# A change to a kernel

A Trainium2 kernel in raw Bass. Each change is traced through the code before it is run; then its result is given, and at the end why.

## The inputs

From the reference program:

~~~python
D_MODEL = 1024
BATCH = 1
SEQ = 256
DEPTH = 1
DEC_BATCH = 8
DEC_SEQ = 1
PAST_LEN = 2048
PAGE_SIZE = 128
POOL_WIDTH = 1024
POOL_WINDOWS = (2, 4, 8, 16)
POOL_GROUPS = len(POOL_WINDOWS)
POOL_GROUP_WIDTH = POOL_WIDTH // POOL_GROUPS
POOL_BUF = max(POOL_WINDOWS) - 1
RET_HEADS = 4
RET_QK_DIM = D_MODEL // RET_HEADS
RET_V_DIM = 2 * D_MODEL // RET_HEADS
RET_QK_WIDTH = RET_HEADS * RET_QK_DIM
RET_V_WIDTH = RET_HEADS * RET_V_DIM
RET_CHUNK = 128
ROPE_BASE = 10000.0
IN_SIZES = (POOL_WIDTH, RET_QK_WIDTH, RET_QK_WIDTH, RET_V_WIDTH, RET_V_WIDTH, D_MODEL, D_MODEL)
IN_WIDTH = sum(IN_SIZES)
IN_SPLITS = tuple(int(s) for s in np.cumsum(IN_SIZES)[:-1])
N_EXPERTS = 32
TOP_K = 4
D_EXPERT = D_MODEL
SWIGLU_LIMIT = 7.0
SWIGLU_ALPHA = 1.702
N_MOD = 6
EPS = 1e-6
kernel_name = "pool_retention_moe_adaln_decode_step"
_drawn_inputs = setup_inputs
def setup_inputs(seed: int = 0) -> dict:
    key = jax.random.key(seed)
    ks = jax.random.split(key, 24)
    f32 = jnp.float32
    D, E, F = D_MODEL, N_EXPERTS, D_EXPERT
    def nrm(k, shape, scale):
        return jax.random.normal(k, shape, f32) * scale
    return {
        "x_prompt": nrm(ks[0], (BATCH, SEQ, D), 1.0),
        "x_sample": nrm(ks[1], (DEC_BATCH, DEC_SEQ, D), 1.0),
        "c_prompt": nrm(ks[2], (BATCH, D), 1.0),
        "c_sample": nrm(ks[3], (DEC_BATCH, D), 1.0),
        "state_pool": nrm(ks[4], (DEPTH, DEC_BATCH, POOL_BUF, POOL_WIDTH), 1.0),
        "state_ret": nrm(ks[5], (DEPTH, DEC_BATCH, RET_HEADS, RET_QK_DIM, RET_V_DIM), 1.0),
        "w_ada": nrm(ks[6], (DEPTH, D, N_MOD * D), 0.5 * D ** -0.5),
        "b_ada": nrm(ks[7], (DEPTH, N_MOD * D), 0.02),
        "norm1_g": 1.0 + nrm(ks[8], (DEPTH, D), 0.1),
        "w_in": nrm(ks[9], (DEPTH, D, IN_WIDTH), D ** -0.5),
        "w_pool": nrm(ks[10], (DEPTH, POOL_GROUPS, POOL_GROUP_WIDTH, POOL_GROUP_WIDTH), POOL_GROUP_WIDTH ** -0.5),
        "pool_scale": 1.0 + nrm(ks[11], (DEPTH, POOL_WIDTH), 0.1),
        "w_up_pool": nrm(ks[12], (DEPTH, POOL_WIDTH, D), POOL_WIDTH ** -0.5),
        "w_up_ret": nrm(ks[13], (DEPTH, RET_V_WIDTH, D), RET_V_WIDTH ** -0.5),
        "w_out": nrm(ks[14], (DEPTH, D, D), D ** -0.5),
        "norm2_g": 1.0 + nrm(ks[15], (DEPTH, D), 0.1),
        "w_router": nrm(ks[16], (DEPTH, D, E), D ** -0.5),
        "b_router": nrm(ks[17], (DEPTH, E), 0.01),
        "w_expert_in": nrm(ks[18], (DEPTH, E, D, 2 * F), D ** -0.5),
        "b_expert_in": nrm(ks[19], (DEPTH, E, 2 * F), 0.01),
        "w_expert_out": nrm(ks[20], (DEPTH, E, F, D), F ** -0.5),
        "b_expert_out": nrm(ks[21], (DEPTH, E, D), 0.01),
        "final_norm_g": 1.0 + nrm(ks[22], (D,), 0.1),
    }
def setup_inputs(seed=0):
    import zlib
    import numpy as np
    out = dict(_drawn_inputs(seed))
    spreads = {}
    factors = {'pool_scale': 2.763, 'b_router': 7.716, 'b_expert_in': 29.991, 'b_expert_out': 36.611}
    for name, (base, spread) in spreads.items():
        noise = np.random.default_rng([zlib.crc32(name.encode()), seed]).standard_normal(out[name].shape)
        drawn = base * np.exp(spread * noise) if base else spread * noise
        out[name] = __import__('jax').numpy.asarray(drawn.astype(out[name].dtype))
    for name, factor in factors.items():
        out[name] = (out[name] * factor).astype(out[name].dtype)
    return out
~~~

## The kernel

This version passes the check below. Parts that the changes do not touch are left out, as marked.

~~~python
from contextlib import ExitStack
import numpy as np
import concourse.bass as bass
from concourse import mybir
F32 = mybir.dt.float32
F32R = mybir.dt.float32r
BF16 = mybir.dt.bfloat16
U32 = mybir.dt.uint32
I32 = mybir.dt.int32
ALU = mybir.AluOpType
ACT = mybir.ActivationFunctionType
AX = mybir.AxisListType.X
P = 128
D = 1024
KC = D // P
TP, TS = 256, 8
T = TP + TS
NB = 1 + TS
COL = 512
HEADS, QK, VD = 4, 256, 512
# ... lines 21 to 29 left out
GROUP = 32
ADA_CHUNKS = 12
ADA_FIRST = 4
ADA_TURNED = (7, 4, 7)
IN_BLOCKS = IN_W // COL
IN_ORDER = (0, 1, 4, 5, 2, 3, 6, 7, 8, 9, 10, 11, 12, 13, 14, 15, 16, 17)
PLAIN = 10
STATE_AT = [(11, 2), (11, 3)] + [(p, j) for p in range(12, 16) for j in range(3)] + [(16, 0), (16, 1)]
# ... lines 38 to 43 stand in the diff
EXT = PAD + TP
POOL_GW = D // len(WINDOWS)
SKIP = 4096.0
SLOTS = 32
SIDES = P // SLOTS
QUARTER = D // SIDES
OVERS = 8
ITEMS = E + T * TOPK // SLOTS
SLOT_STEPS = 2
DUES, BASES = 264, 384
ACC = 4
FED_OUT, FED_SAMPLES, FED_ROWS, FED_ALL = (2, 7, 10), (3, 8), 6, 11
BEGIN_AT = 24
SUM_ROWS, SUM_SAMPLES, SUM_ALL = 5, (2, 4, 6), 7
CHUNKS = 6
GAMMA = [float(np.exp(np.log(np.float32(1) - np.float32(2) ** np.float32(-5 - h)))) for h in range(HEADS)]
TILES = [(0, P), (P, P), (TP, TS)]
# ... lines 61 to 67 stand in the diff
    _at += _w
CONST_W = _at
EARLY_W = CONST["ones"][0] + P
def constant_table():
    t = np.zeros((P, CONST_W), np.float32)
    def put(name, a):
        a = np.asarray(a, np.float32).reshape(a.shape[0], -1)
        t[:a.shape[0], CONST[name][0]:CONST[name][0] + a.shape[1]] = a
# ... lines 76 to 78 left out
    put("cos", np.cos(ang))
    put("sin", np.sin(ang))
    lg = np.log(1.0 - 2.0 ** (-5.0 - np.arange(HEADS)))
    j, i = np.arange(P)[:, None], np.arange(TP)[None, :]
    put("decay", np.stack([np.where(i >= j, np.exp(g * np.maximum(i - j, 0)), 0.0) for g in lg], 1))
    put("kdecay", np.stack([np.exp(g * (TP - 1 - (np.arange(P) + P * a))) for a in range(2) for g in lg], 1))
    put("ident", np.eye(P))
    put("upper", np.triu(np.ones((P, P)), 1))
    put("ones", np.ones((P, P)))
# ... lines 88 to 90 left out
    put("cntinv", np.tile(np.stack([1.0 / np.minimum(w, np.arange(TP) + 1) for w in WINDOWS]).reshape(1, -1), (P, 1)))
# ... lines 92 to 100 left out
def trunk_kernel(nc, x_prompt, x_sample, c_prompt, c_sample, state_pool, state_ret, w_ada, b_ada, norm1_g, w_in,
                 w_pool, pool_scale, w_up_pool, w_up_ret, w_out, norm2_g, w_router, b_router, w_expert_in,
                 b_expert_in, w_expert_out, b_expert_out, final_norm_g, consts,
                 y_prompt, y_sample, new_pool_prompt, new_ret_prompt, new_pool_sample, new_ret_sample):
# ... lines 105 to 107 left out
    with ctx:
        top = [(nc.sbuf_base + 63) // 64 * 64]
        def at(name, shape, offset, dt=F32):
            return nc.alloc_sbuf_tensor_at(name, shape, dt, offset=offset)
        def size(shape, dt=F32):
            return (int(np.prod(shape[1:])) * (2 if dt == BF16 else 4) + 31) // 32 * 32
        def new(name, shape, dt=F32):
            t = at(name, shape, top[0], dt)
            top[0] += size(shape, dt)
            return t
        dead_at = top[0] + 4 * CONST["ones"][0]
# ... lines 119 to 125 left out
        sq_at = top[0]
# ... lines 127 to 129 left out
        dead_end = top[0]
        ring_at = top[0]
        ring = [new(f"ring{s}", [P, KC, COL]) for s in range(RING)]
        work = top[0]
        projT = new("projT", [P, NCH, T])
        h_at = top[0]
        hT = new("hT", [P, KC, T])
        v_at = top[0]
        vtok = new("vtok", [P, 3, HEADS * VD])
        misc = top[0]
        top[0] += 2 * 4096
        c_at = top[0]
        scoresT = new("scoresT", [P, 2, TP + P])
        s_stage_at = top[0]
        s_stage = new("s_stage", [P, 2, VD])
        q_mask = new("q_mask", [P, 2 * HEADS, TS, TS])
        assert top[0] <= nc.sbuf_usable_end, (top[0], nc.sbuf_usable_end)
        xtok = at("xtok", [P, 3, D], v_at)
        rows72 = at("rows72", [72, P], v_at + 12288)
        crow = at("crow", [NB, D], v_at + 12800)
        csil = at("csil", [NB, D], v_at + 16896)
        cT = at("cT", [P, KC, GROUP], c_at)
        gate_at = work + G0 * T * 4
        ext = at("ext", [P, KC, EXT], gate_at)
        sum2 = at("sum2", [P, KC, EXT], gate_at + size([P, KC, EXT]))
        sum4 = at("sum4", [P, 6, EXT], gate_at + 2 * size([P, KC, EXT]))
        spool = at("spool", [TS * BUF, D], gate_at + size([P, KC, EXT]))
        rot_a = at("rot_a", [P, HEADS, T], gate_at)
        rot_b = at("rot_b", [P, HEADS, T], gate_at + size([P, HEADS, T]))
        w_mix = at("w_mix", [P, KC, POOL_GW], gate_at + 16 * T * 4)
        extS = at("extS", [P, KC, TS, 16], gate_at + 23936)
        u_rows = at("u_rows", [BUF + TS, D], gate_at + 28032)
        v_split = at("v_split", [96, HEADS * VD], gate_at + 28 * T * 4, BF16)
        sel_split = at("sel_split", [96, TS * P], sq_at, BF16)
        v_half = at("v_half", [TS, D], gate_at + 25344, BF16)
        vslot = at("vslot", [P, KC, COL], v_at)
        o_rows = at("o_rows", [TS, HEADS * VD], v_at + 16384)
        o_rs = at("o_rs", [P, HEADS, T], v_at + 16384)
        mod_stage = [at("mod_stage0", [P, COL], work)] + [at(f"mod_stage{b}", [P, COL], s_stage_at + 2048 * (b - 1)) for b in (1, 2)]
        b_rows = [at(f"b_rows{b}", [P, COL], misc + 2048 * b) for b in range(2)]
        kdec = at("kdec", [P, 2, D], misc)
        o_sq = [at(f"o_sq{b}", [P, 4, T], misc + b * size([P, 4, T])) for b in range(2)]
        outer = at("outer", [P, 2, 2, VD], misc)
        mergedT = projT[:, K0:K0 + KC, :]
        top[0] = work
        moe_ring = list(ring) + [new(f"moe_ring{s}", [P, KC, COL]) for s in range(RING, CHUNKS)]
# ... lines 176 to 179 left out
        assert top[0] <= work + (G0 + 16) * T * 4
        top[0] = work + (G0 + 16) * T * 4
        xs = at("xs", [P, KC, T], top[0])
# ... lines 183 to 185 left out
        onehot = at("onehot", [P, 3, TOPK, E], top[0])
        act = new("act", [2 * SLOTS, COL])
        product = at("product", [P, 3, TOPK, E], top[0])
        glu_g = new("glu_g", [2 * SLOTS, COL])
        glu_l = new("glu_l", [2 * SLOTS, COL])
        glu_s = new("glu_s", [2 * SLOTS, COL])
        ostage = new("ostage", [SLOTS, D])
        assert top[0] <= h_at
        top[0] = h_at
        sh_first = new("sh_first", [TS, D])
        sh_sample = new("sh_sample", [TS, D])
        lin = at("lin", [2 * SLOTS, COL], h_at)
        assert top[0] <= v_at
        rows_at = top[0] = v_at
        rows = new("rows", [P, 3, D])
        assert top[0] <= v_at + 12544
        top[0] = v_at + 12544
# ... lines 203 to 211 left out
        assert top[0] <= v_at + 14848
        top[0] = v_at + 14848
# ... lines 214 to 218 left out
        slot_rows = new("slot_rows", [P, TP])
        slot_samples = new("slot_samples", [P, SIDES * TS])
        sample_sum = new("sample_sum", [SIDES * TS, QUARTER])
        slot_f = new("slot_f", [P, 1])
        zero_h = new("zero_h", [P, COL], BF16)
        gate_all = new("gate_all", [P, D])
        assert top[0] <= v_at + 27136
# ... lines 226 to 231 stand in the diff
        sw = new("sw", [NB, E])
        up_a = at("up_a", [P, T], top[0])
        up_b = at("up_b", [P, T], top[0] + size([P, T]))
        picked = new("picked", [P, 3, P])
        bias_sel = new("bias_sel", [96, SLOTS], BF16)
        slot_v = new("slot_v", [P, 3, E, 2])
        rankm = new("rankm", [P, 3, E])
# ... lines 239 to 246 left out
        wsum = new("wsum", [P, 3])
        rstd3 = new("rstd3", [P, 3])
        small = new("small", [P, 16])
        maskt = new("maskt", [P, 3, E])
        bias_out = new("bias_out", [96, SLOTS], BF16)
        upper_h = new("upper_h", [P, P], BF16)
        ones_h = new("ones_h", [P, P], BF16)
# ... lines 254 to 259 stand in the diff
        b_half = at("b_half", [96, D], work + G0 * T * 4 + size([96, D]), BF16)
        y_out = [at(f"y_out{t}", [P, D], ring_at + 4096 * t) for t in range(3)]
        y_in = [at(f"y_in{t}", [P, D], rows_at + 4096 * t) for t in range(2)]
        y_sq = [at(f"y_sq{t}", [P, D], ring_at + 12288 + 4096 * t) for t in range(3)]
        ps = ctx.enter_context(nc.psum_tensor("ps", [P, 8, 512], F32))
        def const(name, rows=P):
            a, w = CONST[name]
            return ct[0:rows, a:a + w]
        ident = const("ident")
        ones = const("ones")
# ... lines 270 to 277 left out
        def sem(name):
            return ctx.enter_context(nc.semaphore(name))
# ... lines 280 to 291 left out
        var_ready, std_ready = sem("var_ready"), sem("std_ready")
        ada_ready, ada_staged, ada_turned, mod_ready = sem("ada_ready"), sem("ada_staged"), sem("ada_turned"), sem("mod_ready")
        normed, h_ready = sem("normed"), sem("h_ready")
        in_ready = sem("in_ready")
        even_taken, odd_taken = sem("even_taken"), sem("odd_taken")
        pool_step, pool_done = sem("pool_step"), sem("pool_done")
        tail_turned, tail_copied, tail_stored = sem("tail_turned"), sem("tail_copied"), sem("tail_stored")
        v_turned, v_copied = sem("v_turned"), sem("v_copied")
        rotated, mask_ready = sem("rotated"), sem("mask_ready")
        k_turned, k_copied = sem("k_turned"), sem("k_copied")
# ... lines 302 to 307 stand in the diff
        o_squared, o_added, o_summed = sem("o_squared"), sem("o_added"), sem("o_summed")
        o_normed = sem("o_normed")
        pooled_s = sem("pooled_s")
        mix_ready, mix_taken = sem("mix_ready"), sem("mix_taken")
        up_ready, up_taken = sem("up_ready"), sem("up_taken")
        out_ready, x1_ready = sem("out_ready"), sem("x1_ready")
        dve_step = sem("dve_step")
        route_in, bias_in, mask_sum = sem("route_in"), sem("bias_in"), sem("mask_sum")
# ... lines 316 to 320 left out
        lt_ready, lt_turned, rstd3_ready = sem("lt_ready"), sem("lt_turned"), sem("rstd3_ready")
        rows_ready = sem("rows_ready")
# ... lines 323 to 347 left out
        def spot(i):
            half = slice(4 * (i % 2), 4 * (i % 2) + 4)
# ... lines 350 to 360 left out
        def _(sp):
            def columns(w, c):
                return w.rearrange("(k p) n -> p k n", p=P)[:, :, c * COL:(c + 1) * COL]
# ... lines 364 to 389 left out
            for i in range(shared + 2):
                fetch(i)
            sp.wait_ge(pool_done, 1)
            sp.wait_ge(pooled_s, 1)
            sp.dma_start(w_mix[:], w_pool[0].rearrange("g (c p) n -> p (g c) n", p=P)).then_inc(mix_in, 16)
            sp.wait_ge(in_ready, 4 * (ADA_CHUNKS - ADA_FIRST))
            for i in range(2):
# ... lines 397 to 403 stand in the diff
                fetch(shared - (ADA_CHUNKS - ADA_FIRST) + p)
            ret = [w_up_ret[0, r * D:(r + 1) * D] for r in range(2)]
            for i in range(2):
                sp.wait_ge(st_stored[i], 16 * 2 * TS // SPOTS)
            sp.wait_ge(so_done, TS - 1)
            up(ring[0][:], loaded[0], ret[0], 0)
            sp.wait_ge(in_ready, 4 * (IN_BLOCKS - 1))
# ... lines 411 to 425 left out
            def expert(e, j):
                if j < 4:
                    src = w_expert_in[0, e, 2 * P * j:2 * P * (j + 1)].rearrange("(p a) n -> p (a n)", a=2)
                else:
                    src = w_expert_out[0, e, COL * (j - 4):COL * (j - 3)].rearrange("(p a) n -> p (a n)", a=4)
                sp.dma_start(moe_ring[j][:].rearrange("p k n -> p (k n)"), src).then_inc(moe_loaded[j], 16)
            sp.wait_ge(up_ready, 3 * KC)
            sp.wait_ge(bias_split, 1)
            for j in (1, 2):
                expert(0, j)
            sp.wait_ge(up_taken, 2 * KC)
            for j in (3, 5):
                expert(0, j)
            sp.wait_ge(out_ready, 4)
# ... lines 440 to 445 stand in the diff
                for j in range(CHUNKS):
                    sp.wait_ge(chunk_used[j], due)
                    expert(e, j)
            for t, (t0, n) in enumerate(TILES):
                sp.wait_ge(y_ready, t + 1)
                dst = y_prompt[0, t0:t0 + n] if t < 2 else y_sample[:, 0]
                sp.dma_start(dst, y_out[t][0:n]).then_inc(y_stored, 16)
# ... lines 453 to 459 stand in the diff
        def _(pe):
            def turn(out, in_):
                return nc.tensor.transpose(out, in_, ident[0:in_.shape[0], 0:in_.shape[0]])
            pe.wait_ge(const_in, 16)
            pe.wait_ge(c_silu, 1)
            for k in range(KC):
                mm = turn(ps[:, 7, k * NB:(k + 1) * NB], csil[:, k * P:(k + 1) * P])
            mm.then_inc(c_turned, 1)
# ... lines 468 to 476 left out
            def sum_squares(base):
                for k in range(KC):
                    pe.wait_ge(sq_ready, base + k + 1)
                    nc.tensor.matmul(ps[:, 6, 0:T], ones, sq[:, k % 2, :], start=(k == 0), stop=(k == KC - 1)).then_inc(sq_summed, 1)
# ... lines 481 to 487 left out
            def ada_rows(at_load, n):
                pe.wait_ge(loaded[slot_of(at_load)], 16 * nth_of(at_load))
                chunk = ada_chunk(at_load, n)
                if n < ADA_FIRST:
                    for j in range(2):
                        k = 2 * n + j
                        for g in range(4):
                            mm = nc.tensor.matmul(ps[GROUP * g:GROUP * (g + 1), 4, :], cT[:, k, :], chunk[:, j, g * COL:(g + 1) * COL],
                                                  start=(k == 0), stop=(k == KC - 1))
                else:
                    k = n - ADA_FIRST
                    for half in range(2):
                        for g in range(4):
                            c = 4 * half + g
                            mm = nc.tensor.matmul(ps[GROUP * g:GROUP * (g + 1), 5 + half, :], cT[:, k, :], chunk[:, c * COL:(c + 1) * COL],
# ... lines 503 to 509 left out
            def tails_turned():
                pe.wait_ge(pool_done, 1)
# ... lines 512 to 515 left out
            def keys_turned():
                pe.wait_ge(rotated, 1)
                for g in range(4):
# ... lines 519 to 523 left out
                    for k in range(4):
                        mm = turn(ps[:, V_TURNED[g], k * P:(k + 1) * P], projT[:, K0 + 4 * hp + k, t * P:(t + 1) * P])
                    mm.then_inc(k_turned, 1)
            def values_turned(first, end):
                for g in range(first, end):
                    c4, t = g // 3, g % 3
                    t0, n = TILES[t]
                    pe.wait_ge(even_taken, 2 * (7 + c4))
                    pe.wait_ge(odd_taken, 2 * (7 + c4))
                    if g < 4:
                        pe.wait_ge(k_copied, 2 * g + 2)
                    elif g < 9:
                        pe.wait_ge(v_copied, g - 3)
                    elif g < 11:
                        pe.wait_ge(o_taken, g - 8)
                    else:
                        pe.wait_ge(state_taken, 1)
                    bank = V_TURNED[g % 4] if g < 9 else (5, 6, 4)[g - 9]
                    for k in range(4):
                        mm = turn(ps[0:n, bank, k * P:(k + 1) * P], projT[:, V0 + 4 * c4 + k, t0:t0 + n])
                    mm.then_inc(v_turned, 1)
            def scores(h):
                if h == 0:
                    pe.wait_ge(rotated, 2)
                    pe.wait_ge(v_copied, 6)
                else:
                    pe.wait_ge(score_taken, 2 * h)
                for t, cols, at0 in ((0, TP, 0), (1, P, TP)):
                    for c in range(2):
                        mm = nc.tensor.matmul(ps[:, 7, at0:at0 + cols], projT[:, K0 + 2 * h + c, t * P:(t + 1) * P],
                                              projT[:, Q0 + 2 * h + c, TP - cols:TP], start=(c == 0), stop=(c == 1))
                mm.then_inc(scored, 1)
            def retained(h, half):
                if half == 0:
                    pe.wait_ge(k_copied, 8)
                    pe.wait_ge(v_copied, 9 if h == 0 else 12)
                    pe.wait_ge(score_taken, 2 * (h + 1))
                elif h == 0:
                    pe.wait_ge(v_copied, 12)
                for c in (2 * half, 2 * half + 1):
                    n = 4 * h + c
# ... lines 565 to 574 stand in the diff
                    mm = nc.tensor.matmul(ps[:, 4, :], kdec[:, t, n * P:(n + 1) * P], vtok[:, t, h * VD:(h + 1) * VD], start=(t == 0), stop=(t == 1))
                mm.then_inc(state_ready, 1)
# ... lines 577 to 583 stand in the diff
                elif n >= 2:
                    pe.wait_ge(outer_ready, 2 * (n - 1))
                nc.tensor.matmul(ps[:, 4 + n % 2, :], sel_split[:, b * P:(b + 1) * P], v_split[:, h * VD:(h + 1) * VD],
                                 start=True, stop=True).then_inc(v_spread, 1)
            def state_rows(b):
                if b == 0:
                    pe.wait_ge(mask_ready, 1)
                    pe.wait_ge(score_taken, 2 * HEADS)
                pe.wait_ge(s_updated, HEADS * (b + 1))
                for c in range(2):
                    for h in range(HEADS):
# ... lines 595 to 613 left out
            def squares_summed(h):
                if h == 0:
                    pe.wait_ge(outer_ready, 2 * TS * HEADS)
                    pe.wait_ge(so_copied, 1)
                pe.wait_ge(o_added, h + 1)
                nc.tensor.matmul(ps[:, 4 + h, 0:T], ones, o_sq[h % 2][:, 0, :], start=True, stop=True).then_inc(o_summed, 1)
# ... lines 620 to 701 left out
            for j in range(2):
                a = (ring[2], ring[1])[j]
                pe.wait_ge(loaded[2 - j], 16 * (slot_loads[2 - j] + 1))
                for m in range(4):
                    bank = up_bank(4 * j + m)
                    for k in range(KC):
                        mm = nc.tensor.matmul(ps[:, bank, 0:T], a[:, k, m * P:(m + 1) * P], projT[:, Q0 + k, :], start=(k == 0), stop=(k == KC - 1))
                    mm.then_inc(up_ready, 1)
            pe.wait_ge(o_normed, 1)
            for j in range(2):
                b0, b1 = ((ring[0], vslot), (ring[2], ring[1]))[j]
                for m in range(4):
                    n = 4 * j + m
                    bank = up_bank(KC + n)
# ... lines 716 to 719 left out
                    for k in range(KC):
                        mm = nc.tensor.matmul(ps[:, bank, 0:T], b0[:, k, m * P:(m + 1) * P], projT[:, V0 + k, :], start=(k == 0), stop=False)
# ... lines 722 to 726 left out
                    for k in range(KC):
                        mm = nc.tensor.matmul(ps[:, bank, 0:T], b1[:, k, m * P:(m + 1) * P], projT[:, V0 + KC + k, :], start=False, stop=(k == KC - 1))
# ... lines 729 to 736 left out
            def scaled_turned(k):
# ... lines 738 to 741 left out
                nc.tensor.matmul(ps[E:2 * E, 6, 0:T], ones[:, 0:E], sq[:, k % 2, :], start=(k == 0), stop=(k == KC - 1)).then_inc(xs_used, 1)
# ... lines 743 to 758 left out
                    for k in range(KC):
                        mm = nc.tensor.matmul(ps[:, 4 + n % 2, 0:T], w[:, k, m * P:(m + 1) * P], mergedT[:, k, :], start=(k == 0), stop=(k == KC - 1))
                    mm.then_inc(out_ready, 1)
                    if n >= 1:
                        scaled_turned(n - 1)
            scaled_turned(KC - 1)
            pe.wait_ge(lt_ready, 1)
# ... lines 766 to 771 stand in the diff
                for k in range(t + 1):
                    mm = nc.tensor.matmul(ps[:, 5, t * E:(t + 1) * E], upper_h[:] if k == t else ones_h[:], mask_h[:, k, :],
# ... lines 774 to 779 stand in the diff
            def ends_counted():
                pe.wait_ge(items_summed, 1)
                for last, table in ((False, "upper"), (True, "ident")):
                    nc.tensor.matmul(ps[:, 6, ENDS:ENDS + E], item_nb[:], const(table, E)[:, 0:E], start=not last, stop=last)
                for last, table in ((False, "upper"), (True, "ident")):
                    mm = nc.tensor.matmul(ps[0:E, 6, END:END + 1], const(table, E)[:, 0:E], item_nb[:, 0:1], start=not last, stop=last)
                mm.then_inc(counted, 1)
            def items_due():
                pe.wait_ge(dues_ready, 1)
                nc.tensor.matmul(ps[:, 1, DUES:DUES + ITEMS + 1], ones[0:E], item_due[:], start=True, stop=True)
# ... lines 790 to 801 left out
            def combine(i):
                pe.wait_ge(sum_fed, FED_OUT[i])
                for t in range(2):
                    for g in range(SIDES):
                        slots = slice(SLOTS * g, SLOTS * (g + 1))
# ... lines 807 to 809 left out
            def gather(q, first=False):
                pe.wait_ge(picked_ready, 3 * q + 3)
                for t, (t0, n) in enumerate(TILES):
                    if first and t < 2:
                        pe.wait_ge(rows_ready, 2 * t + 2)
# ... lines 815 to 831 left out
            def side(bank, g):
                return ps[SLOTS * g:SLOTS * (g + 1), bank, :]
            def biases(q):
                pe.wait_ge(bias_sel_ready, q + 1)
                pe.wait_ge(hidden_taken, 2 * q + 2)
                for g in range(SIDES):
                    nc.tensor.matmul(side(0, g), bias_sel[:], bsplit[:, g * COL:(g + 1) * COL], start=True, stop=False)
            def hidden(j, e):
                pe.wait_ge(moe_loaded[j], e * 16 + 16)
                w = moe_ring[j][:].rearrange("p k n -> p (k n)").rearrange("p (a n) -> p a n", a=2)
                for a in range(2):
                    for g in range(SIDES):
                        mm = nc.tensor.matmul(side(0, g), xgT[:, a, j * SLOTS:(j + 1) * SLOTS], w[:, a, g * COL:(g + 1) * COL],
# ... lines 845 to 852 left out
            def outward(q, e):
# ... lines 854 to 856 left out
                    nc.tensor.matmul(side(2, g)[:, 0:QUARTER], bias_out[:], bsplit_out[:, g * QUARTER:(g + 1) * QUARTER], start=True, stop=False)
                pe.wait_ge(act_taken, q + 1)
                for h in range(2):
                    pe.wait_ge(moe_loaded[4 + h], e * 16 + 16)
                    w = moe_ring[4 + h][:].rearrange("p k n -> p (k n)").rearrange("p (a n) -> p a n", a=4)
                    for a in range(4):
                        for g in range(SIDES):
# ... lines 864 to 872 stand in the diff
            items_due()
            hidden(1, 0)
            pe.wait_ge(routes_ready, 1)
            pick(0, None)
            hidden(2, 0)
            prev = pe.value_load(last_i[0:1, 0:1], min_val=E - 2, max_val=ITEMS - 2)
            second = pe.value_load(item_i[0:1, 1:2], min_val=0, max_val=E - 1)
# ... lines 880 to 884 left out
            def item(q, kept=False):
# ... lines 886 to 888 left out
                biases(q)
# ... lines 890 to 897 left out
                if kept:
# ... lines 899 to 910 left out
            biases(prev + 1)
# ... lines 912 to 936 left out
        def _(act_e):
# ... lines 938 to 947 left out
            for k in range(KC):
                act_e.wait_ge(x_turned, k + 1)
                nc.scalar.copy(xT[:, k, :], ps[:, k % 4, 0:T]).then_inc(x_copied, 1)
# ... lines 951 to 962 left out
            act_e.wait_ge(x_copied, KC)
            squares(0)
            for g in range(2):
                act_e.wait_ge(pool_turned, g + 1)
                for k in range(4):
                    mv = nc.scalar.copy(extS[:, 4 * g + k, :, 0:BUF], ps[:, 2 + g, k * 120:(k + 1) * 120].rearrange("p (b t) -> p b t", t=BUF))
                mv.then_inc(pool_copied, 1)
# ... lines 970 to 980 stand in the diff
                    c4, t = g // 3, g % 3
# ... lines 982 to 988 stand in the diff
                    nc.scalar.copy(projT[:, V0 + n, 0:TP], ps[:, 5 + n % 2, 0:TP]).then_inc(o_taken, 1)
            def make_outer(n):
                h, b = n % HEADS, n // HEADS
                act_e.wait_ge(v_spread, n + 1)
                if n >= 2:
                    act_e.wait_ge(s_updated, n - 1)
                for c in range(2):
                    nc.scalar.activation(outer[:, n % 2, c, :], ps[:, 4 + n % 2, :], ACT.Copy,
                                         scale=projT[:, K0 + 2 * h + c, TP + b:TP + b + 1]).then_inc(outer_ready, 1)
            def take_mixed(n):
# ... lines 999 to 1001 left out
                nc.scalar.activation(projT[:, Q0 + n, :], ps[:, 6, 0:T], ACT.Copy, scale=vecT[:, 64 + n:65 + n]).then_inc(mix_taken, 1)
# ... lines 1003 to 1008 left out
            for p in range(IN_BLOCKS):
                first = 4 * IN_ORDER[p]
                if p == PLAIN:
                    act_e.wait_ge(pool_done, 1)
                    act_e.wait_ge(rotated, 2)
# ... lines 1014 to 1017 left out
                for j in range(4):
                    if p < PLAIN and j % 2 == 0:
                        act_e.wait_ge(in_ready, 4 * p + j + 1)
                        nc.scalar.copy(projT[:, first + j, :], ps[:, j, 0:T]).then_inc(even_taken, 1)
# ... lines 1022 to 1050 left out
            for k in range(KC):
                act_e.wait_ge(x1_ready, k + 1)
                if k >= 2:
                    act_e.wait_ge(xs_used, k - 1)
                nc.scalar.activation(xs[:, k, 0:TP], xT[:, k, 0:TP], ACT.Copy, scale=scale2[:, k, 0:1]).then_inc(xs_ready, 1)
                nc.scalar.activation(sq[:, k % 2, :], xT[:, k, :], ACT.Square).then_inc(sq_ready, 1)
            act_e.wait_ge(var_ready, 3)
            nc.scalar.activation(rstd3[:], rstd3[:], ACT.Sqrt).then_inc(std_ready, 1)
            act_e.wait_ge(rstd3_ready, 1)
# ... lines 1060 to 1065 stand in the diff
            def take_gathered(q):
                act_e.wait_ge(xg_turned, q + 1)
                nc.scalar.copy(xgT[:].rearrange("p a s -> p (a s)"), ps[:, 3, 0:2 * P]).then_inc(xgT_ready, 1)
            def squash(q, last=False):
                act_e.wait_ge(chunk_used[3], q + 1)
                nc.scalar.copy(lin[:], ps[2 * SLOTS:P, 0, :]).then_inc(lin_ready, 1)
                act_e.wait_ge(lin_ready, q + 1)
                act_e.sem_inc(hidden_taken, 1)
# ... lines 1074 to 1077 left out
            def take_hidden(q):
                act_e.wait_ge(act_turned, q + 1)
                nc.scalar.copy(actT[:].rearrange("p a s -> p (a s)"), ps[:, 3, 2 * P:2 * P + 8 * SLOTS]).then_inc(act_taken, 1)
            def take_outward(q):
# ... lines 1082 to 1084 left out
                for g in range(SIDES):
                    side = slice(SLOTS * g, SLOTS * (g + 1))
                    mv = nc.scalar.activation(ostage[:, g * QUARTER:(g + 1) * QUARTER], ps[side, 2, 0:QUARTER], ACT.Copy, scale=slots_w[side, bass.ds(q, 1)])
                mv.then_inc(eo_taken, 1)
            take_gathered(0)
            def take_scaled(q):
                act_e.wait_ge(chunk_used[5], q + 1)
                act_e.wait_ge(slots_taken, SLOT_STEPS * q + SLOT_STEPS)
                nc.scalar.activation(out_rows[:], ps[:, 2, 0:QUARTER], ACT.Copy, scale=slots_w[:, bass.ds(q, 1)]).then_inc(eo_taken, 1)
# ... lines 1094 to 1125 left out
        def _(dve):
# ... lines 1127 to 1173 left out
            def rotate(first, scale):
                v = projT[:, first:first + KC, :].rearrange("p (h c) t -> p h c t", c=2)
                x1, x2 = v[:, :, 0, :], v[:, :, 1, :]
                cos, sin = over(const("cos"), HEADS), over(const("sin"), HEADS)
                stt(rot_a[:], x2, scale, sin, ALU.mult, ALU.mult).then_inc(dve_step, 1)
                stt(rot_b[:], x1, scale, sin, ALU.mult, ALU.mult).then_inc(dve_step, 1)
                done[0] += 2
                dve.wait_ge(dve_step, done[0])
                stt(x1, x1, scale, cos, ALU.mult, ALU.mult).then_inc(dve_step, 1)
                stt(x2, x2, scale, cos, ALU.mult, ALU.mult).then_inc(dve_step, 1)
# ... lines 1184 to 1189 left out
                dve.sem_inc(rotated, 1)
# ... lines 1191 to 1194 left out
            dve.wait_ge(pool_done, 1)
            dve.wait_ge(even_taken, 8)
            dve.wait_ge(odd_taken, 8)
            rotate(K0, float(QK) ** -0.5)
# ... lines 1199 to 1223 left out
            for g in range(2):
                dve.wait_ge(tail_turned, g + 1)
                cp(u_rows[:, g * COL:(g + 1) * COL], ps[0:BUF + TS, 5 + g, :]).then_inc(tail_copied, 1)
            take_block(8, 3)
            take_block(9, 1)
            def take_scores(h):
# ... lines 1230 to 1232 left out
                dec = const("decay")[:, h * TP:(h + 1) * TP]
                tt(scoresT[:, h % 2, 0:TP], ps[:, 7, 0:TP], dec, ALU.mult).then_inc(score_taken, 1)
                tt(scoresT[:, h % 2, TP:TP + P], ps[:, 7, TP:TP + P], dec[:, 0:P], ALU.mult).then_inc(score_taken, 1)
            def take_state(n):
                dve.wait_ge(state_ready, n + 1)
                if n >= 2:
                    dve.wait_ge(state_stored[n % 2], 16 * (n // 2))
                cp(s_stage[:, n % 2, :], ps[:, 4, :]).then_inc(state_taken, 1)
            def split_high(i):
                rest, high = vtok[0:TS, 2, i * D:(i + 1) * D], v_split[0:TS, i * D:(i + 1) * D]
                if i == 0:
                    dve.wait_ge(split_prepared, 2)
                    dve.wait_ge(v_copied, 12)
# ... lines 1246 to 1248 left out
            def split_low(i):
                rest, cols = vtok[0:TS, 2, i * D:(i + 1) * D], slice(i * D, (i + 1) * D)
                step(cp(v_split[GROUP:GROUP + TS, cols], v_half[:]))
                step(tt(rest, rest, v_half[:], ALU.subtract))
                step(cp(v_split[2 * GROUP:2 * GROUP + TS, cols], rest))
# ... lines 1254 to 1257 left out
            take_state(0)
            take_scores(1)
            take_state(1)
            take_state(2)
            split_high(0)
            take_scores(2)
            take_state(3)
            split_low(0)
            take_state(4)
# ... lines 1267 to 1274 stand in the diff
                if n % 2 == 0:
                    dve.wait_ge(st_loaded[i % SPOTS], 16 * (i // SPOTS + 1))
                dve.wait_ge(outer_ready, 2 * (n + 1))
# ... lines 1278 to 1284 stand in the diff
            dve.wait_ge(so_turned, 1)
            cp(projT[:, V0:V0 + 16, TP:T], ps[:, 6, 0:16 * TS].rearrange("p (c t) -> p c t", t=TS)).then_inc(so_copied, 1)
            for h in range(HEADS):
                dve.wait_ge(o_squared, h + 1)
                step(tt(o_sq[h % 2][:, 0:2, :], o_sq[h % 2][:, 0:2, :], o_sq[h % 2][:, 2:4, :], ALU.add))
                tt(o_sq[h % 2][:, 0, :], o_sq[h % 2][:, 0, :], o_sq[h % 2][:, 1, :], ALU.add).then_inc(o_added, 1)
            dve.wait_ge(o_summed, HEADS)
            ts(o_rs[:], ps[:, 4:8, 0:T], 1.0 / VD, EPS, ALU.mult, ALU.add).then_inc(var_ready, 1)
# ... lines 1293 to 1314 left out
            for n in range(KC):
# ... lines 1316 to 1322 left out
                elif n == 2:
                    step(cp(upper_h[:], const("upper")))
                    step(cp(ones_h[:], ones))
# ... lines 1326 to 1372 left out
            for h in range(2):
                cols = slice(h * COL, (h + 1) * COL)
                stt(rows[0:TS, 2, cols], ps[0:TS, (7, 4)[h], :], rstd3[0:TS, 2:3], sh_sample[:, cols], ALU.mult, ALU.add).then_inc(last_rows_ready, 1)
# ... lines 1376 to 1378 left out
            step(ts(item_nb[:], ones[0:E], item_n[:, 0:1], 1.0, ALU.mult, ALU.add))
# ... lines 1380 to 1427 left out
            take_slots(0, slice(0, 1))
# ... lines 1429 to 1435 left out
            def spread_slots(q):
                step(cp(slot_f[:], slots_u[:, bass.ds(q, 1)]))
                for g in range(SIDES):
                    side = slice(SLOTS * g, SLOTS * (g + 1))
# ... lines 1440 to 1491 left out
        def _(pool):
# ... lines 1493 to 1500 left out
            for g in range(8):
                pool.dma_start(b_rows[g // 4][GROUP * (g % 4):GROUP * (g % 4 + 1)],
                               b_ada[:, 2 * D + g * COL:2 * D + (g + 1) * COL].broadcast_to([GROUP, COL])).then_inc(rows_biased, 16)
# ... lines 1504 to 1515 left out
            for g, sums in enumerate((sum2[:, 0:2], sum4[:, 0:2], sum2[:, 4:6], sum4[:, 4:6])):
                w = sums[:, :, PAD:EXT]
                step(tt(w, w, over(const("cntinv")[:, g * TP:(g + 1) * TP], 2), ALU.mult))
                step(tt(projT[:, U0 + 2 * g:U0 + 2 * g + 2, 0:TP], w, ext[:, 2 * g:2 * g + 2, PAD:EXT], ALU.subtract))
            pool.sem_inc(pool_done, 1)
            pool.dma_start(new_pool_sample[0, :, 0:BUF - 1], state_pool[0, :, 1:BUF]).then_inc(tail_stored, 16)
            pool.wait_ge(tail_copied, 2)
            pool.dma_start(new_pool_prompt[0, 0], u_rows[0:BUF]).then_inc(tail_stored, 16)
            pool.dma_start(new_pool_sample[0, :, BUF - 1], u_rows[BUF:BUF + TS]).then_inc(tail_stored, 16)
            pool.wait_ge(ada_staged, 3)
            for g in range(4):
                kind, half = g // 2, g % 2
                pool.dma_start(kept_rows[kind, :, half * COL:(half + 1) * COL], mod_stage[1 + kind][GROUP * (2 + half):GROUP * (2 + half) + NB]).then_inc(rows_kept, 16)
            pool.wait_ge(tail_stored, 48)
# ... lines 1530 to 1536 stand in the diff
                b, hp = i // 2, i % 2
                pool.wait_ge(s_updated, 2 * i + 2)
                pool.dma_start(new_ret_sample[0, b, 2 * hp:2 * hp + 2].rearrange("h (c p) v -> p (h c) v", p=P), spot(i)).then_inc(st_stored[i % SPOTS], 16)
            pool.wait_ge(rows_kept, 64)
            pool.wait_ge(in_ready, 4 * IN_BLOCKS)
            pool.dma_start(sh_first[:], kept_rows[0, 0:1].broadcast_to([TS, D])).then_inc(rows_back, 16)
            for g in range(SIDES):
                pool.dma_start(sh_q[SLOTS * g:SLOTS * (g + 1)], kept_rows[0, 0:1, g * QUARTER:(g + 1) * QUARTER].broadcast_to([SLOTS, QUARTER])).then_inc(rows_back, 16)
# ... lines 1545 to 1562 left out
                step(cp(dst[64:96], full[64:96]))
            pool.sem_inc(bias_split, 1)
            step(nc.gpsimd.memset(b_full[:, 0:11 * P], 0.0))
            for i in range(2):
                pool.dma_start(moe_rows.rearrange("t n -> (t n)").rearrange("(p i n) -> p i n", p=96, i=2)[:, i, :], b_full[:, 0:11 * P]).then_inc(moe_cleared, 16)
            pool.wait_ge(moe_cleared, 32)
            pool.sem_inc(rows_free, 1)
            pool.wait_ge(mask_sum, 1)
# ... lines 1571 to 1576 stand in the diff
            for g in range(SIDES):
                cols = slice(g * QUARTER, (g + 1) * QUARTER)
                pool.dma_start(gate_side[SLOTS * g:SLOTS * (g + 1)], kept_rows[1, 0:1, cols].broadcast_to([SLOTS, QUARTER])).then_inc(gates_in, 16)
                pool.dma_start(gate_sample[TS * g:TS * (g + 1)], kept_rows[1, 1:NB, cols]).then_inc(gates_in, 16)
            prev = pool.value_load(last_i[0:1, 0:1], min_val=E - 2, max_val=ITEMS - 2)
            def bias_column(dst, e, ready):
                column = const("eye96", 96)[:, bass.ds(e, 1)]
# ... lines 1584 to 1627 left out
_OUTS = [(1, TP, D), (TS, 1, D), (1, 1, BUF, D), (1, 1, HEADS, QK, VD), (1, TS, BUF, D), (1, TS, HEADS, QK, VD)]
# ... lines 1629 to 1644 left out
~~~

## The check

Each version is built for the chip and then run in the instruction-level simulator with its race detector on. The run must end, and the outputs must be finite and agree with the reference within bounds. A version can fail by a data race, a semaphore race, a deadlock, NaN or inf, wrong values, a read of memory that it has not written, or a refusal by the build. The simulator fills memory that was never written with NaN and refuses most reads of bytes that still belong to an earlier tile.

## Change 1, to the kernel above

~~~diff
--- before.py
+++ after.py
@@ -38,6 +38,7 @@
 HEADS_AT = {(9, 3): (0,), (10, 1): (1, 2), (10, 2): (3,), (10, 3): (4,), (11, 0): (5, 6), (11, 1): (7,)}
 SCORES_AT = {(9, 2): 0, (9, 3): 1, (10, 2): 2, (10, 3): 3}
 SPOTS = 4
+EARLY_STATES = 6
 V_TURNED = (4, 7, 5, 6)
 RING = 3
 PAD = 16
@@ -61,7 +62,7 @@
 CONST = {}
 _at = 0
 for _name, _w in [("ident", P), ("iota", P), ("selc", T), ("iota3", 3 * E), ("slotval", 3), ("over", 8), ("eye96", 36),
-                  ("ones", P), ("upper", P), ("cos", T), ("sin", T), ("decay", HEADS * TP), ("kdecay", 2 * HEADS),
+                  ("ones", P), ("upper", P), ("align", 1), ("cos", T), ("sin", T), ("decay", HEADS * TP), ("kdecay", 2 * HEADS),
                   ("sel", TS * P), ("eye8", TS * TS), ("cntinv", 4 * TP),
                   ("slot", P), ("skip", 1)]:
     CONST[_name] = (_at, _w)
@@ -226,6 +227,7 @@
         top[0] = v_at + 27136
         sample_rows = new("sample_rows", [SIDES * TS, QUARTER])
         top[0] = v_at + 27136 + size([NB, D])
+        late_at = top[0]
         g_final = new("g_final", [P, D])
         lt = new("lt", [2 * E, 3 * P])
         rb = new("rb", [P, 3, E])
@@ -254,6 +256,10 @@
         mask_h = new("mask_h", [P, 3, E], BF16)
         sh_q = new("sh_q", [P, QUARTER])
         assert top[0] <= nc.sbuf_usable_end, (top[0], nc.sbuf_usable_end)
+        ct_at = dead_at - 4 * CONST["ones"][0]
+        kdec_late = at("kdec_late", [P, 2, QK], ct_at + 4 * CONST["cos"][0])
+        v_late = at("v_late", [P, 2, VD], ct_at + 4 * CONST["cntinv"][0])
+        late_stage = at("late_stage", [P, 2, VD], late_at)
         b_full = at("b_full", [96, 2 * D], v_at + 16384)
         b_full_out = at("b_full_out", [96, D], work + (G0 + 16) * T * 4)
         b_part = at("b_part", [96, D], work + G0 * T * 4)
@@ -302,6 +308,7 @@
         scored, score_taken = sem("scored"), sem("score_taken")
         o_ready, o_taken = sem("o_ready"), sem("o_taken")
         state_ready, state_taken, state_stored = sem("state_ready"), sem("state_taken"), [sem("state_stored0"), sem("state_stored1")]
+        late_stored = sem("late_stored")
         v_spread, outer_ready, s_updated = sem("v_spread"), sem("outer_ready"), sem("s_updated")
         so_done = sem("so_done")
         so_rows, so_turned, so_copied = sem("so_rows"), sem("so_turned"), sem("so_copied")
@@ -397,7 +404,7 @@
                 fetch_state(i)
             for p in range(PLAIN, PLAIN + 3):
                 fetch(shared - (ADA_CHUNKS - ADA_FIRST) + p)
-            sp.wait_ge(state_ready, 2 * HEADS)
+            sp.wait_ge(state_ready, EARLY_STATES)
             for p, first, end in ((13, 2, 4), (14, 4, 7), (15, 7, 10), (16, 10, 13), (17, 13, 16)):
                 for i in range(first, end):
                     fetch_state(i)
@@ -440,6 +447,9 @@
             expert(0, 0)
             sp.wait_ge(out_ready, KC)
             expert(0, 4)
+            for n in range(EARLY_STATES, 2 * HEADS):
+                sp.wait_ge(state_taken, n + 1)
+                sp.dma_start(new_ret_prompt[0, 0, n // 2, (n % 2) * P:(n % 2 + 1) * P], late_stage[:, n % 2, :]).then_inc(late_stored, 16)
             sp.wait_ge(dues_ready, 1)
             for e in range(1, E):
                 due = sp.value_load(cum_i[0:1, e - 1:e], min_val=1, max_val=ITEMS)
@@ -453,7 +463,8 @@
             sp.wait_ge(y_stored, 48)
             sp.wait_ge(tail_stored, 48)
             for par in range(2):
-                sp.wait_ge(state_stored[par], 16 * HEADS)
+                sp.wait_ge(state_stored[par], 16 * EARLY_STATES // 2)
+            sp.wait_ge(late_stored, 16 * (2 * HEADS - EARLY_STATES))
             for i in range(SPOTS):
                 sp.wait_ge(st_stored[i], 16 * 2 * TS // SPOTS)
         @block.tensor
@@ -565,10 +576,13 @@
                     if n >= 2:
                         pe.wait_ge(o_taken, n - 1)
                     cols = slice(h * VD + c * P, h * VD + (c + 1) * P)
-                    nc.tensor.matmul(ps[:, 5 + n % 2, 0:TP], vtok[:, 0, cols], scoresT[:, h % 2, 0:TP], start=True, stop=True)
-                    nc.tensor.matmul(ps[:, 5 + n % 2, P:TP], vtok[:, 1, cols], scoresT[:, h % 2, TP:TP + P],
+                    v0, v1 = [v_late[:, t, c * P:(c + 1) * P] if h == HEADS - 1 else vtok[:, t, cols] for t in range(2)]
+                    nc.tensor.matmul(ps[:, 5 + n % 2, 0:TP], v0, scoresT[:, h % 2, 0:TP], start=True, stop=True)
+                    nc.tensor.matmul(ps[:, 5 + n % 2, P:TP], v1, scoresT[:, h % 2, TP:TP + P],
                                      start=False, stop=True, skip_group_check=True).then_inc(o_ready, 1)
                 n = 2 * h + half
+                if n >= EARLY_STATES:
+                    return
                 if n >= 1:
                     pe.wait_ge(state_taken, n)
                 for t in range(2):
@@ -577,7 +591,7 @@
             def spread(n):
                 b, h = n // HEADS, n % HEADS
                 if n == 0:
-                    pe.wait_ge(state_taken, 2 * HEADS)
+                    pe.wait_ge(state_taken, EARLY_STATES)
                     pe.wait_ge(o_taken, 16)
                     pe.wait_ge(split_prepared, 2)
                     pe.wait_ge(values_split, 2)
@@ -766,6 +780,13 @@
             for t in range(3):
                 mm = turn(ps[:, 5, t * 2 * E:(t + 1) * 2 * E], lt[:, t * P:(t + 1) * P])
             mm.then_inc(lt_turned, 1)
+            for t in range(2):
+                mm = nc.tensor.matmul(ps[:, 6, :], kdec_late[:, t, 0:P], v_late[:, t, :], start=(t == 0), stop=(t == 1))
+            mm.then_inc(state_ready, 1)
+            pe.wait_ge(rows_ready, 1)
+            for t in range(2):
+                mm = nc.tensor.matmul(ps[:, 0, :], kdec_late[:, t, P:2 * P], v_late[:, t, :], start=(t == 0), stop=(t == 1))
+            mm.then_inc(state_ready, 1)
             COUNTS, ENDS, END = 0, 1, 1 + E
             pe.wait_ge(mask_sum, 1)
             for t in range(3):
@@ -774,6 +795,7 @@
                                           start=(k == 0), stop=(k == t))
             mm.then_inc(ranked, 1)
             pe.wait_ge(rows_ready, 2)
+            pe.wait_ge(state_taken, EARLY_STATES + 1)
             for t in range(3):
                 mm = nc.tensor.matmul(ps[0:E, 6, COUNTS:COUNTS + 1], mask_h[:, t, :], ones_h[:, 0:1], start=(t == 0), stop=(t == 2))
             mm.then_inc(counted, 1)
@@ -864,9 +886,10 @@
                             mm = nc.tensor.matmul(side(2, g)[:, 0:QUARTER], actT[:, a, h * SLOTS:(h + 1) * SLOTS], w[:, a, g * QUARTER:(g + 1) * QUARTER],
                                                   start=False, stop=(h == 1 and a == 3))
                     mm.then_inc(chunk_used[4 + h], 1)
+            pe.wait_ge(state_taken, 2 * HEADS)
+            biases(0)
             gather(0, True)
             ends_counted()
-            biases(0)
             turn_gathered(0)
             pe.wait_ge(xgT_ready, 1)
             hidden(0, 0)
@@ -970,11 +993,13 @@
             modulate(hT, scale1, 0, 1)
             def take_keys():
                 act_e.wait_ge(late_const, 16)
+                act_e.wait_ge(rotated, 2)
                 for g in range(4):
                     t, hp = g // 2, g % 2
                     act_e.wait_ge(k_turned, g + 1)
                     for h in (2 * hp, 2 * hp + 1):
-                        nc.scalar.activation(kdec[:, t, h * QK:(h + 1) * QK], ps[:, V_TURNED[g], (h % 2) * QK:(h % 2 + 1) * QK], ACT.Copy,
+                        kept = kdec_late[:, t, :] if h == HEADS - 1 else kdec[:, t, h * QK:(h + 1) * QK]
+                        nc.scalar.activation(kept, ps[:, V_TURNED[g], (h % 2) * QK:(h % 2 + 1) * QK], ACT.Copy,
                                              scale=const("kdecay")[:, t * HEADS + h:t * HEADS + h + 1]).then_inc(k_copied, 1)
             def take_values(first, end):
                 for g in range(first, end):
@@ -982,7 +1007,10 @@
                     n = TILES[t][1]
                     bank = V_TURNED[g % 4] if g < 9 else (5, 6, 4)[g - 9]
                     act_e.wait_ge(v_turned, g + 1)
-                    nc.scalar.copy(vtok[0:n, t, c4 * COL:(c4 + 1) * COL], ps[0:n, bank, :]).then_inc(v_copied, 1)
+                    if g == 9:
+                        act_e.wait_ge(pool_done, 1)
+                    kept = v_late[:, t, :] if c4 == HEADS - 1 and t < 2 else vtok[0:n, t, c4 * COL:(c4 + 1) * COL]
+                    nc.scalar.copy(kept, ps[0:n, bank, :]).then_inc(v_copied, 1)
             def take_retained(first):
                 for n in (first, first + 1):
                     act_e.wait_ge(o_ready, n + 1)
@@ -1060,6 +1088,10 @@
             for t in range(2):
                 for h in range(2):
                     nc.scalar.activation(rows[:, t, h * COL:(h + 1) * COL], ps[:, 2 * t + h, :], ACT.Copy, scale=rstd3[:, t:t + 1]).then_inc(rows_ready, 1)
+            act_e.wait_ge(state_ready, EARLY_STATES + 1)
+            nc.scalar.copy(late_stage[:, 0, :], ps[:, 6, :]).then_inc(state_taken, 1)
+            act_e.wait_ge(state_ready, EARLY_STATES + 2)
+            nc.scalar.copy(late_stage[:, 1, :], ps[:, 0, :]).then_inc(state_taken, 1)
             act_e.wait_ge(exp_in, 1)
             nc.scalar.activation(wk[:], wk[:], ACT.Exp).then_inc(exp_out, 1)
             act_e.sem_inc(eo_taken, 1)
@@ -1267,8 +1299,6 @@
             take_scores(3)
             take_state(5)
             split_high(1)
-            take_state(6)
-            take_state(7)
             split_low(1)
             for n in range(TS * HEADS):
                 i, h = n // 2, n % HEADS
@@ -1278,7 +1308,7 @@
                 at_h = spot(i)[:, 2 * (n % 2):2 * (n % 2) + 2, :]
                 stt(at_h, at_h, GAMMA[h], outer[:, n % 2], ALU.mult, ALU.add).then_inc(s_updated, 1)
             for par in range(2):
-                dve.wait_ge(state_stored[par], 16 * HEADS)
+                dve.wait_ge(state_stored[par], 16 * EARLY_STATES // 2)
             dve.wait_ge(so_done, TS)
             for h in range(HEADS):
                 cp(o_rows[:, h * VD:(h + 1) * VD], ps[GROUP * h:GROUP * h + TS, 7, :]).then_inc(so_rows, 1)
@@ -1530,7 +1560,7 @@
             pool.wait_ge(pooled_s, 1)
             nc.gpsimd.memset(v_split[:], 0.0).then_inc(split_prepared, 1)
             cp(sel_split[:], const("sel", 96)).then_inc(split_prepared, 1)
-            for n in range(2 * HEADS):
+            for n in range(EARLY_STATES):
                 pool.wait_ge(state_taken, n + 1)
                 pool.dma_start(new_ret_prompt[0, 0, n // 2, (n % 2) * P:(n % 2 + 1) * P], s_stage[:, n % 2, :]).then_inc(state_stored[n % 2], 16)
             for i in range(2 * TS):
@@ -1571,6 +1601,7 @@
             first = const("eye96", 96)[:, 0:1].broadcast_to([96, SLOTS])
             cp(bias_sel[:], first).then_inc(bias_sel_ready, 1)
             cp(bias_out[:], first).then_inc(out_bias_ready, 1)
+            pool.wait_ge(late_stored, 16 * (2 * HEADS - EARLY_STATES))
             pool.wait_ge(routes_ready, 1)
             pool.dma_start(g_final[:], final_norm_g.unsqueeze(0).broadcast_to([P, D])).then_inc(late_in, 16)
             pool.dma_start(gate_all[:], kept_rows[1, 0:1].broadcast_to([P, D])).then_inc(late_in, 16)
~~~

### Trace

1. Hunks in order.
   - New constant `EARLY_STATES = 6`.
   - A one-column `align` entry in `CONST` before `cos`.
   - `late_at` marks the start of `g_final`.
   - `kdec_late` lies over `cos`/`sin`, `v_late` over `cntinv`, `late_stage` over `late_at`.
   - New semaphore `late_stored`.
   - SP's `state_ready` wait drops 8→6. SP gains two stores and new final waits.
   - PE: head 3 reads `v_late`; `retained` returns early for n=6,7; `spread(0)` waits for `state_taken` 6. Two late products go to banks 6 and 0. There is a wait before COUNTS, and `biases(0)` moves ahead of `gather`.
   - ACT: `rotated` 2 before the keys, `pool_done` at g=9, and two late copies.
   - DVE drops `take_state(6)` and `take_state(7)` and waits 48 stored.
   - Pool stores six states and waits for `late_stored` before `g_final`.

2. Constant offsets. ident 0, iota 128, selc 256, iota3 520, slotval 616, over 619, eye96 627, ones 663, upper 791, align 919, cos 920, sin 1184, decay 1448, kdecay 2472, sel 2480, eye8 3504, cntinv 3568, slot 4592, skip 4720, width 4721.
   - `kdec_late` is 512 floats, 920..1432, below decay at 1448. Its byte offset 3680 is 115·32.
   - `v_late` is 1024 floats, 3568..4592, exactly `cntinv`.
   - `EARLY_W` stays 791.
   - The table grows 18880→18884 bytes, 32 after rounding. Lines 119-129 are hidden, so no total can be formed.

3. Can `kdec_late` overwrite cos or sin while DVE rotates? The readers are the `rotate` calls, the second raising `rotated` to 2. `act_e.wait_ge(rotated, 2)` stands before the first copy. The late-table DMA is covered by `late_const`. Does this wait close a cycle? The second rotation must take Q blocks at positions 4 and 5 of `IN_ORDER`. `scores(0)` already needs `rotated` 2 at (9,2). The call place of `take_keys` is in omitted lines, so a cycle is not shown.

4. Can `v_late` overwrite `cntinv` early? The printed reader is Pool's `tt(w, w, over(const("cntinv")...` before `pool.sem_inc(pool_done, 1)`. Group g=9 is c4=3, t=0, the first write to `v_late`, and ACT waits for `pool_done` there. g=10 follows on ACT. g=11 has t=2 and stays in `vtok`, where `split_high` reads it after `v_copied` 12.

5. Head 3 readers. `retained(3, 0)` waits `k_copied` 8 and `v_copied` 12 before using `v_late`. Column slices `c*P` for c=0..3 cover 512. `take_keys` still raises `k_copied` 8 times. The early states n=0..5 use `kdec` columns 0..767 only, all still written.

6. SP's lowered wait. It guarded state fetches that may land in `vslot` (the body of `spot` is partly omitted), over `vtok` tiles 0 and 1. At `state_ready` 6, PE has finished `retained(2, 1)`. Matmuls complete in program order, so output products n≤11 and states 0..5 have been read. Remaining head 3 reads go to `v_late`. ACT's late writes for c4=3, t<2 go there too. No `vtok` tile 0/1 access remains after this value.

7. Counts of early states. Parity 0 stores n=0,2,4 and parity 1 n=1,3,5: 3·16=48 each, equal to `16 * EARLY_STATES // 2`. `take_state(5)` waits 32 on parity 1, met by n=1,3. `spread(0)` writes bank 4 after `state_taken` 6, the last early read of it. Outer products overwrite `kdec` only after `v_spread`, which PE raises after the early states. The removed DVE calls carried waits on PE and on stores; `split_low` touches tile 2 and its own buffers, while state updates have `outer_ready` and `st_loaded`.

8. First late product, bank 6. PE has waited `lt_ready` and turned `lt` in bank 5. Bank 6 held logits and square sums that feed `lt`; some of the producing lines are omitted. Two matmuls, t=0 start and t=1 stop, raise `state_ready` to 7. ACT copies and raises `state_taken` to 7. COUNTS next writes bank 6, after the new `pe.wait_ge(state_taken, EARLY_STATES + 1)`. The second group does not clobber the first.

9. Second late product, bank 0. Its previous reader is ACT's first `rows` copy (t=0, h=0), closed by `rows_ready` 1. That copy depends on `rstd3_ready`, hence on `lt_turned`, issued earlier by PE, so there is no cycle. ACT's copy raises `state_taken` to 8. The next bank 0 write is `biases(0)`, behind `state_taken` 8. ACT waits for `state_ready` 8 before the exponent; PE reaches that product before waiting for `mask_sum`. No cycle here either.

10. Does the moved `biases(0)` hang? It needs `bias_sel_ready` 1 and `hidden_taken` 2. Pool raises the first after `mask_sum`, and its new `late_stored` wait stands after that increment. The two initial increments of `hidden_taken` are in lines left out, so whether they come before DVE's wait on `counted` is not visible. Bank 0 keeps `start=True` there and hidden's `start=False` afterwards; `gather`'s bank is omitted, though `turn_gathered` uses bank 3 and the dues bank 1.

11. `late_stage` space. `late_at` is v_at+27136+4096 = v_at+31232, and the stage ends at +35328, exactly `g_final`'s 4096 bytes, so `lt` starts beyond. Below lie the tail of misc (ends +32768) and `scoresT` (to +35840), plus `o_sq[1]` to +33024. All finish before the output projection. The new owner `g_final` is loaded by Pool after `late_stored` 32. Both stores raise 16 each and SP waits for 32 in total.

12. Store contents. n=6 goes to head 3 rows 0..127 from `kdec_late[:, t, 0:P]`; n=7 to rows 128..255 from columns 128..255. Stage indices are 0 and 1, each written once. ACT reads PSUM and writes SBUF in F32, and the matmul output is 512 F32, one bank.

13. Do hidden tiles lie over `kdec_late` or `v_late` before the late products? `dead_at` starts at `ones`, which is still read by `items_due`, after the late products. Any tiles from there must begin later; no placement in the table besides `kdec_late` and `v_late` is printed.

14. Weighing. No certain fault appears. The riskiest access is the state fetch after `state_ready` 6, closed by head 3 living in `v_late`. The remaining risks are the `hidden_taken` order and hidden tiles in the constant table. The forecast is that the version passes.

Verdict before the run: it passes the check (chance of passing: 75 in 100).

### Result

The version passed the check. It also gave the right result on a Trainium2 chip.

## Why change 1 passed

A near version failed with a data race:

~~~text
PsumBankConflict: PSUM bank conflict (core 0): DVE READ(ps) and the earlier PE WRITE(ps) both use PSUM bank 5, partitions 0-31, and nothing orders them: the earlier instruction is PE instruction #1311 and engine DVE is only synchronized with PE instructions through #1307.
Prior Instruction I-2635 :  PE Matmult out=[dt.float32@ps_set+2816:[[4096, 128], [1, 256]]] in=[dt.float32@v_late_168_set+768:[[1024, 128], [1, 256]], dt.float32@kdec_late_167_set+256:[[512, 128], [1, 128]]] start_tensor_calc=False stop_tensor_calc=True tile_size=(128, 128) tile_position=(0, 0)  update:S[state_ready]++1
[cut]
~~~

From that version to this one (the hunks that bear on the fault; 4 others are left out):

~~~diff
--- before.py
+++ after.py
@@ -779,7 +781,6 @@
                 mm = turn(ps[:, 5, t * 2 * E:(t + 1) * 2 * E], lt[:, t * P:(t + 1) * P])
             mm.then_inc(lt_turned, 1)
-            for bank, cols in ((6, slice(0, 2 * P)), (5, slice(2 * P, 4 * P))):
-                for t in range(2):
-                    mm = nc.tensor.matmul(ps[:, bank, 2 * P:4 * P], kdec_late[:, t, 0:P], v_late[:, t, cols], start=(t == 0), stop=(t == 1))
+            for t in range(2):
+                mm = nc.tensor.matmul(ps[:, 6, :], kdec_late[:, t, 0:P], v_late[:, t, :], start=(t == 0), stop=(t == 1))
             mm.then_inc(state_ready, 1)
             pe.wait_ge(rows_ready, 1)
@@ -795,4 +796,5 @@
             mm.then_inc(ranked, 1)
             pe.wait_ge(rows_ready, 2)
+            pe.wait_ge(state_taken, EARLY_STATES + 1)
             for t in range(3):
                 mm = nc.tensor.matmul(ps[0:E, 6, COUNTS:COUNTS + 1], mask_h[:, t, :], ones_h[:, 0:1], start=(t == 0), stop=(t == 2))
@@ -1088,6 +1090,5 @@
                     nc.scalar.activation(rows[:, t, h * COL:(h + 1) * COL], ps[:, 2 * t + h, :], ACT.Copy, scale=rstd3[:, t:t + 1]).then_inc(rows_ready, 1)
             act_e.wait_ge(state_ready, EARLY_STATES + 1)
-            nc.scalar.copy(late_stage[:, 0, 0:2 * P], ps[:, 6, 2 * P:4 * P])
-            nc.scalar.copy(late_stage[:, 0, 2 * P:4 * P], ps[:, 5, 2 * P:4 * P]).then_inc(state_taken, 1)
+            nc.scalar.copy(late_stage[:, 0, :], ps[:, 6, :]).then_inc(state_taken, 1)
             act_e.wait_ge(state_ready, EARLY_STATES + 2)
             nc.scalar.copy(late_stage[:, 1, :], ps[:, 0, :]).then_inc(state_taken, 1)
~~~

The easiest place to break is where PE issues the first late product: straight after `lt_turned`, while DVE may still read the turned `lt` in bank 5. Now the product goes whole to `ps[:, 6, :]`, whose earlier results feed `lt`, as far as the printed lines show, and so are read before `lt_ready`. ACT copies it, and `pe.wait_ge(state_taken, EARLY_STATES + 1)` holds PE's COUNTS write to bank 6 until then. The second product enters bank 0 after `rows_ready` 1; `biases(0)` follows only after `state_taken` 8.

The near version put half of the first product in bank 5, columns 256 to 511. The message names `ps_set+2816`, which is 5·512+256, `v_late` +768 and `kdec_late` +256: the t=1 matmul of that half, PE #1311. DVE was ordered only through #1307, likely the last `lt` transpose, since exactly four matmuls follow it. `turn` uses only columns 0 to 191 of bank 5, so disjoint columns did not help.

The deciding rule is in the message and in the Trainium skill's PSUM page: two engines on one bank and quadrant must be ordered, whatever the columns. The page calls this a hardware error; no chip run of the near version is shown. It also lacked the `state_taken` wait before COUNTS; the message does not report that place.

The trace in hindsight. The forecast was right. Steps 8 and 9 decided it: bank 6 is entered after `lt_ready` and left after `state_taken` 7, bank 0 is entered after `rows_ready` 1 and left after `state_taken` 8. Step 8 noted that the turned `lt` sits in bank 5 but did not say that keeping the product out of it matters. The recounted table offsets, 48 and 32 store counts, and stage end +35328 hold.

The result settles the doubts in steps 3, 10 and 13: the `take_keys` call place, the first `hidden_taken` increments, and hidden tiles in the constant table. Those steps, part of step 6 (`spot`), step 8's account of what bank 6 held before, and step 9's link from `rstd3_ready` to `lt_turned` rested on left-out lines or inference.

To carry over. When a product is added between existing PSUM uses, check by whole bank, not by columns, that the earlier bank's reader on another engine has finished before the write, and that the next writer waits for the new copy.
